# A change to a kernel

A Trainium2 kernel in Tile for eight cores. Each change is traced through the code before it is run; then its result is given, and at the end why.

## The inputs

From the reference program:

~~~python
D_MODEL = 2048
BATCH = 1
SEQ = 256
DEPTH = 1
CTX_LEN = 256
GRID_W = 64
Q_BLOCK = 128
ROPE_THETA = 10000.0
NORM_EPS = 1e-6
MLA_HEADS = 8
MLA_Q_LORA = 768
MLA_KV_LORA = 512
MLA_NOPE = 128
MLA_ROPE = 64
MLA_V = 128
GQA_HEADS = 8
GQA_KV_HEADS = 2
GQA_HEAD_DIM = 128
D_FF = 5632
CONV_W = 3
N_BRANCH = 2
KV_COLS = MLA_KV_LORA + MLA_ROPE + 2 * GQA_KV_HEADS * GQA_HEAD_DIM
Q_COLS = MLA_Q_LORA + GQA_HEADS * GQA_HEAD_DIM
GATE_COLS = N_BRANCH * D_MODEL
IN_COLS = KV_COLS + Q_COLS + GATE_COLS
KV_SPLITS = [MLA_KV_LORA, MLA_KV_LORA + MLA_ROPE, MLA_KV_LORA + MLA_ROPE + GQA_KV_HEADS * GQA_HEAD_DIM]
kernel_name = "hybrid_mla_gqa_convffn_dit_prefix"
_drawn_inputs = setup_float32
def setup_float32(seed: int = 0) -> dict:
    key = jax.random.key(0)
    ks = jax.random.split(key, 24)
    f32 = jnp.float32
    def nrm(k, shape, scale):
        return jax.random.normal(k, shape, f32) * scale
    def gain(k, shape):
        return 1.0 + 0.01 * jax.random.normal(k, shape, f32)
    L, D = DEPTH, D_MODEL
    return {
        "x": nrm(ks[0], (BATCH, SEQ, D), 1.0),
        "c": nrm(ks[1], (BATCH, D), 1.0),
        "ctx": nrm(ks[2], (BATCH, CTX_LEN, D), 1.0),
        "c_ctx": nrm(ks[3], (D,), 0.5),
        "w_ada": nrm(ks[4], (L, D, 6 * D), 0.5 * D ** -0.5),
        "b_ada": nrm(ks[5], (L, 6 * D), 0.01),
        "norm1_g": gain(ks[6], (L, D)),
        "w_in": nrm(ks[7], (L, D, IN_COLS), D ** -0.5),
        "mla_q_norm_g": gain(ks[8], (L, MLA_Q_LORA)),
        "w_q_up": nrm(ks[9], (L, MLA_Q_LORA, MLA_HEADS * (MLA_NOPE + MLA_ROPE)), MLA_Q_LORA ** -0.5),
        "mla_kv_norm_g": gain(ks[10], (L, MLA_KV_LORA)),
        "w_kv_up": nrm(ks[11], (L, MLA_KV_LORA, MLA_HEADS * (MLA_NOPE + MLA_V)), MLA_KV_LORA ** -0.5),
        "gqa_q_norm_g": gain(ks[12], (L, GQA_HEAD_DIM)),
        "gqa_k_norm_g": gain(ks[13], (L, GQA_HEAD_DIM)),
        "w_br_a": nrm(ks[14], (L, MLA_HEADS * MLA_V, D), (MLA_HEADS * MLA_V) ** -0.5),
        "w_br_b": nrm(ks[15], (L, GQA_HEADS * GQA_HEAD_DIM, D), (GQA_HEADS * GQA_HEAD_DIM) ** -0.5),
        "w_out": nrm(ks[16], (L, D, D), D ** -0.5),
        "norm2_g": gain(ks[17], (L, D)),
        "w_up": nrm(ks[18], (L, D, 2 * D_FF), D ** -0.5),
        "conv_w": nrm(ks[19], (L, CONV_W, 2 * D_FF), CONV_W ** -0.5),
        "conv_b": nrm(ks[20], (L, 2 * D_FF), 0.01),
        "w_down": nrm(ks[21], (L, D_FF, D), D_FF ** -0.5),
        "final_norm_g": gain(ks[22], (D,)),
    }
def setup_float32(seed=0):
    import zlib
    import numpy as np
    out = dict(_drawn_inputs(seed))
    spreads = {}
    factors = {'ctx': 4.397,
     'c_ctx': 3.467,
     'b_ada': 6.384,
     'norm1_g': 8.0,
     'mla_q_norm_g': 8.0,
     'w_q_up': 4.285,
     'mla_kv_norm_g': 8.0,
     'gqa_q_norm_g': 8.0,
     'gqa_k_norm_g': 8.0,
     'norm2_g': 8.0,
     'conv_b': 8.0,
     'final_norm_g': 5.664}
    for name, (base, spread) in spreads.items():
        noise = np.random.default_rng([zlib.crc32(name.encode()), seed]).standard_normal(out[name].shape)
        drawn = base * np.exp(spread * noise) if base else spread * noise
        out[name] = __import__('jax').numpy.asarray(drawn.astype(out[name].dtype))
    for name, factor in factors.items():
        out[name] = (out[name] * factor).astype(out[name].dtype)
    return out
def setup_inputs():
    return {k: jnp.asarray(v).astype(jnp.bfloat16) for k, v in setup_float32(0).items()}
~~~

## The kernel

This version passes the check below. Parts that the changes do not touch are left out, as marked.

~~~python
import numpy as np
import ml_dtypes
import concourse.bass as bass
import concourse.tile as tile
from concourse import mybir
F32 = mybir.dt.float32
BF = mybir.dt.bfloat16
H = mybir.dt.float16
I32 = mybir.dt.int32
ACT = mybir.ActivationFunctionType
ALU = mybir.AluOpType
AX = mybir.AxisListType
P = 128
EPS = 1e-6
RG = [list(range(8))]
def input_shard_spec():
    m = ("core_a", "core_b", "hbm")
    return {
        "ctx": (None, m, None),
        "c": (None, m),
        "c_ctx": (m,),
        "w_ada": (None, m, None),
# ... lines 23 to 30 left out
def _tables():
    t = np.arange(256)
    row, col = (t // 64).astype(np.float32), (t % 64).astype(np.float32)
    def cs(rot):
# ... lines 35 to 37 left out
        C = np.zeros((rot, 256), np.float32)
        S = np.zeros((rot, 256), np.float32)
        R = np.zeros((rot, rot), np.float32)
# ... lines 41 to 45 left out
                S[sl] = np.sin(ang)
            for i in range(q):
                R[a * 2 * q + i, a * 2 * q + q + i] = -1.0
                R[a * 2 * q + q + i, a * 2 * q + i] = 1.0
        return C, S, R
    Ca, Sa, Ra = cs(64)
    Cb, Sb, Rb = cs(128)
    def factors(C):
        rot = C.shape[0]
        A, B = np.ones((rot, 4), np.float32), np.ones((rot, 64), np.float32)
        A[:rot // 2], B[rot // 2:] = C[:rot // 2, ::64], C[rot // 2:, :64]
        return np.concatenate([A, B], 1)
    fa, ga, fb, gb = factors(Ca), factors(Sa), factors(Cb), factors(Sb)
    c2 = np.concatenate([fb, gb, np.concatenate([fa, ga], 0), np.concatenate([fa, fa], 0), np.concatenate([ga, ga], 0)], 1)
    return c2.astype(np.float16)
def kernel(tc, ins, outs):
    nc = tc.nc
    out = outs[0]
    c2d = nc.inline_tensor(_tables(), name="const_b")
    sy, ve, sc, pe, gp = nc.sync, nc.vector, nc.scalar, nc.tensor, nc.gpsimd
    r_sc = sc.partition_id()
    r_pe = pe.partition_id()
    r_ve = ve.partition_id()
    r_gp = gp.partition_id()
    from contextlib import ExitStack
    with ExitStack() as es:
        es.enter_context(tc.manual_schedule(engines={mybir.EngineType.SP, mybir.EngineType.PE, mybir.EngineType.Activation,
                                                       mybir.EngineType.Pool}))
        sb = es.enter_context(tc.tile_pool(name="sb", bufs=1))
        ps = es.enter_context(tc.tile_pool(name="ps", bufs=1, space=bass.MemoryType.PSUM))
        wk = es.enter_context(tc.tile_pool(name="wk", bufs=2))
        def T(shape, dt, name, tag=None):
            return sb.tile(shape, dt, name=name, tag=tag or name)
        def mm_bank(name="mmb"):
            return ps.tile([P, 512], F32, name=name, tag="mm", bufs=6)
        def tr_bank(dt, n, name="trb"):
            return ps.tile([P, n], dt, name=name, tag="tr", bufs=2)
        G1 = T([P, 8272], H, "G1")
        G2 = T([P, 6240], H, "G2")
        G3 = T([P, 4160], H, "G3")
        g_ada1 = T([P, 8, 64], H, "g_ada1")
        g_ada2 = T([P, 512], H, "g_ada2")
        def blk(G, lo, n):
            return G[:, lo:lo + 8 * n].rearrange("p (r f) -> p r f", r=8)
        g_xn = [blk(G1, 4096 * i, 512) for i in range(2)]
        g_y0, g_yp = [blk(G1, 0, 128), blk(G1, 1024, 128)], [blk(G1, 2048, 128), blk(G1, 3072, 64), blk(G1, 3584, 64)]
        g_f0, g_fp = [blk(G1, 4096, 128), blk(G1, 5120, 130)], [blk(G1, 6176, 128), blk(G1, 7200, 64), blk(G1, 7712, 70)]
        g_u = blk(G2, 0, 520)
        g_c = blk(G2, 4160, 260)
        g_m = [blk(G2, 2048 * i, 256) for i in range(2)]
        g_o = [blk(G3, 2048 * i, 256) for i in range(2)]
        g_x1 = [blk(G3, 0, 256), blk(G3, 2048, 260)]
        g_a2, g_a5, g_ag = blk(g_ada2, 0, 16), blk(g_ada2, 128, 32), blk(g_ada2, 384, 16)
        def dep(ins_, after):
            for a in after:
                tc.add_manual_dep(ins_.ins, a.ins.name, mybir.DependencyInfo(mybir.DependencyClass.Sync, mybir.DependencyReason.DATA),
                                  reason="queue order")
        held = {}
        def load(dst, src, after=(), eng=None):
            i = (eng or sy).dma_start(out=dst, in_=src)
            dep(i, list(after))
            return i
        c1 = T([P, 256], H, "c1")
        xr = T([P, 2, 512], BF, "xr")
        load(xr[:, 0, :], ins["x"][0, bass.ds(r_sc * 32, 32), :].rearrange("t (q f) -> (t q) f", q=4), eng=sc)
        sc.preload_act_table_set("natural_log_exp_and_others")
        cc_ = T([P, 2, 2], BF, "cc")
        wada_d = ins["w_ada"][0].rearrange("(p j) c -> p j c", j=2)
        adaw = []
        for ch in range(6):
            adaw.append(T([P, 2, 2048], BF, "adaw%d" % ch, tag=["A1", "A0"][ch]) if ch < 2 else None)
        def load_ada(ch, after=(), h=None):
            if adaw[ch] is None:
                adaw[ch] = T([P, 2, 2048], BF, "adaw%d" % ch, tag=["A1", "A0", "A2", "A3", "big5", "wg1"][ch])
            o, n = (0, 2048) if h is None else h if isinstance(h, tuple) else (h * 1024, 1024)
            return load(adaw[ch][:, :, o:o + n], wada_d[:, :, ch * 2048 + o:ch * 2048 + o + n], after)
        load_ada(1, (), (0, 1024))
        load(xr[:, 1, :], ins["ctx"][0].rearrange("t (q f) -> (t q) f", q=4))
        load(cc_[:, 0, :], ins["c"][0].rearrange("(p j) -> p j", j=2))
        load(cc_[:, 1, :], ins["c_ctx"][:].rearrange("(p j) -> p j", j=2))
        load_ada(1, (), (1024, 1024))
        load_ada(0)
        ident, ones = c1[:, 0:128], c1[:, 128:256]
        idb = T([P, P], BF, "idb")
        id32 = T([P, P], F32, "id32")
        blk32 = T([P, P], F32, "blk32")
        ve.memset(ident, 0.0)
        ve.memset(blk32[:], 1.0)
        ve.memset(ones, 1.0)
        gp.affine_select(out=ident, in_=ident, compare_op=ALU.not_equal, fill=1.0, base=0, pattern=[[-1, P]], channel_multiplier=1)
        b4 = blk32[:].rearrange("p (a b) -> p a b", b=4)
        gp.affine_select(out=b4, in_=b4, compare_op=ALU.is_ge, fill=0.0, base=0, pattern=[[-4, 32], [0, 4]], channel_multiplier=1)
        gp.affine_select(out=b4, in_=b4, compare_op=ALU.is_ge, fill=0.0, base=3, pattern=[[4, 32], [0, 4]], channel_multiplier=-1)
        ve.tensor_copy(idb[:], ident)
        ve.tensor_copy(id32[:], ident)
        v1 = T([112, P], BF, "v1")
        load(v1[0:96, :], ins["b_ada"][0].rearrange("(b p) -> b p", p=P))
# ... lines 143 to 159 left out
        es.enter_context(nc.allow_low_precision(reason="fp16 activations"))
        cm = tc.collective(replica_groups=RG, sems=24, shared_outs=[G1[:], G2[:], G3[:], g_ada1[:], g_ada2[:]])
        cc = es.enter_context(cm)
        sems = list(cc.sems)
        def gather(dst, src, i, a2a=False):
            kw = dict(rearrange="R p S f -> S p R f") if a2a else dict(repeat="R p f -> S p R f")
            if src.dtype == H:
                src, d32 = src.bitcast(F32), dst.bitcast(F32)
            else:
                d32 = dst
            inc = cc.remote_dma_broadcast_einops(d32, src, remote_sem=sems[i], **kw)
            cc.wait_inc(sems[i], inc, acquire=[dst])
        epst = T([P, 3], F32, "epst")
        for i, f in enumerate((1.0, 128.0, 192.0)):
            ve.memset(epst[:, i:i + 1], EPS * f)
        def rsqrt(dst, src, scale, kind=0):
            f = (1.0, 128.0, 192.0)[kind]
            sc.activation(dst, src, ACT.Ln, bias=epst[:, kind:kind + 1], scale=scale * f)
            sc.activation(dst, dst, ACT.Exp, scale=-0.5)
        def warm(n, rhs=None):
            pw = ps.tile([P, 512], F32, name="pw", tag="tr", bufs=2)
            for _ in range(n):
                pe.matmul(pw[:, 0:256], ident, c1[:, 0:256] if rhs is None else rhs, start=True, stop=True)
        rot = T([P, 3, 128], H, "rot")
        idg = ident.rearrange("p (a h q) -> p a h q", a=2, h=2)
        idk = c1[0:64, 0:64].rearrange("p (a h q) -> p a h q", a=2, h=2)
        og = rot[:, 0].rearrange("p (a h q) -> p a h q", a=2, h=2)
# ... lines 187 to 201 left out
        for v in (0, 1):
            sq = wk.tile([P, 512], H, name="sqx", tag="pp")
# ... lines 204 to 207 left out
        pss_ = tr_bank(F32, 512, "pss_")
        pe.matmul(pss_[:, 0:2], blk32[:], ss[:], start=True, stop=True)
        rsqrt(rs[:], pss_[:, 0:2], 1.0 / 2048)
        for v in range(2):
            ve.tensor_scalar_mul(dg[:, v, :], ident, rs[:, v:v + 1])
        for v in range(2):
            pxv = mm_bank("pxv")
            for b in range(4):
                pe.matmul(pxv[:, b * 128:(b + 1) * 128], xr[:, v, b * 128:(b + 1) * 128], dg[:, v, :], start=True, stop=True)
            px.append(pxv)
        for h in range(2):
            for v in range(2):
                o = xnt[:, h * 512:(h + 1) * 512].rearrange("p (q b v t) -> p v q b t", q=2, b=4, v=2)[:, v]
                i = px[v][:].rearrange("p (b t q) -> p q b t", b=4, q=4)[:, 2 * h:2 * h + 2]
                for q in range(2):
                    if v == 0:
                        ve.tensor_copy(o[:, q], i[:, q])
                    else:
                        sc.activation(o[:, q], i[:, q], ACT.Copy)
            if h == 0:
                gather(g_xn[0], xnt[:, 0:512], 0)
        sc.activation(ce[:], ccf, ACT.Exp, scale=-1.0)
        ve.tensor_scalar_add(ce[:], ce[:], 1.0)
# ... lines 231 to 235 left out
        ve.tensor_tensor(sct[:, :, 2:4].rearrange("p j v -> p v j"), cf[:], sct[:, :, 0:2].rearrange("p j v -> p v j"), ALU.subtract)
        pa = mm_bank("pa")
        for ch in (1, 0):
            for b in range(16):
# ... lines 240 to 246 left out
        ve.tensor_tensor(ada1[:].rearrange("p (b v) -> p b v", v=2), ada1f[:].rearrange("p (b v) -> p b v", v=2), pav[:, :, 1], ALU.add)
        gather(g_ada1[:], ada1[:], 2)
        gather(g_xn[1], xnt[:, 512:1024], 1)
        v1t = T([P, 112], F32, "v1t")
        pv = tr_bank(BF, 1024, "pv")
# ... lines 252 to 258 left out
        def vcol(n, i=0, k=1):
            w, o = voff[n]
            return vt[w][:, o + i:o + i + k]
# ... lines 262 to 266 left out
        load(c2[:], c2d[:])
        def expand(src, name):
            t = T([P, 256], H, name)
            gp.tensor_tensor(t[:].rearrange("p (r c) -> p r c", r=4), src[:, 0:4].unsqueeze(2).to_broadcast([P, 4, 64]),
                             src[:, 4:68].unsqueeze(1).to_broadcast([P, 4, 64]), ALU.mult)
            return t[:]
        load(wu[2][:], win[:, :, bass.ds(r_sp * 128 + 1856, 128)])
        vl = T([11, 4, P], BF, "vl")
        vn = T([18, P], BF, "vn")
        def load_vecs():
            a0 = r_sp * 704
            for m0, c0, n, w in ((0, 0, 5, 128), (6, 5632, 5, 128), (5, 640, 1, 64), (5, 5632 + 640, 1, 64)):
                p0 = 64 if c0 == 5632 + 640 else 0
                load(vl[m0:m0 + n, 0:3, p0:p0 + w], ins["conv_w"][0][:, bass.ds(a0 + c0, n * w)].rearrange("k (b p) -> b k p", p=w))
                load(vl[m0:m0 + n, 3, p0:p0 + w], ins["conv_b"][0][bass.ds(a0 + c0, n * w)].rearrange("(b p) -> b p", p=w))
            load(vn[0:16, :], ins["norm2_g"][0].rearrange("(b p) -> b p", p=P))
            load(vn[16:18, :], ins["final_norm_g"][:].rearrange("(b p) -> b p", p=P))
# ... lines 284 to 292 left out
        for j in range(16):
            gx = g_xn[j // 8].rearrange("p r (j v t) -> p j v r t", j=8, v=2)[:, j % 8]
            for v in (0, 1):
                o = z[:, j, 0:256] if v == 1 else z[:, j, 256:512]
                o = o.rearrange("p (r t) -> p r t", r=8)
                if v == 1 and j in (4, 7, 10, 13):
                    gp.tensor_scalar(o, gx[:, v], am[:, v, j:j + 1], am[:, v, 16 + j:17 + j], ALU.mult, ALU.add)
                elif v == 0 or j in (2, 14):
# ... lines 301 to 306 left out
        def stats(pstile, dstbuf):
            sq = wk.tile([P, 256], H, name="sq", tag="sq")
            sc.activation(sq[:], pstile[:, 0:256], ACT.Square)
            pt = tr_bank(F32, 512, "pst")
            for t in range(2):
                pe.matmul(pt[:, t:t + 1], sq[:, t * 128:(t + 1) * 128], ones[:, 0:1], start=True, stop=True)
            return ve.tensor_copy(dstbuf, pt[:, 0:2])
        ug = T([P, 3], F32, "ug")
        ve.tensor_copy(ug[:, 0:2], v2t[:, bass.ds(ve.snap((r_ve // 2) * 2 + voff["mla_kv_norm_g"][1]), 2)])
        ve.tensor_copy(ug[:, 2:3], v2t[:, bass.ds(ve.snap(r_ve + voff["mla_q_norm_g"][1]), 1)])
        su = T([P, 520], H, "su01")
        pus = [mm_bank("pu") for _ in range(2)]
        for j in range(16):
            for i in range(2):
                pe.matmul(pus[i][:, 0:256], wu[0][:, j, i * 128:(i + 1) * 128], z[:, j, bass.ds(half, 256)], start=j == 0, stop=j == 15)
        pc = mm_bank("pc")
        for j in range(16):
            if j == 2:
                for i in range(2):
                    ve.tensor_scalar_mul(su[:, i * 256:(i + 1) * 256], pus[i][:, 0:256], ug[:, i:i + 1])
                    done_u = stats(pus[i], su[:, 512 + 4 * i:516 + 4 * i].bitcast(F32))
                gather(g_u, su[:], 3)
            pe.matmul(pc[:, 0:256], wu[1][:, j, :], z[:, j, bass.ds(lat6, 256)], start=j == 0, stop=j == 15)
        pq = mm_bank("pq")
        suc = T([P, 260], H, "suc")
        for j in range(16):
            if j == 6:
                ve.tensor_scalar_mul(suc[:, 0:256], pc[:, 0:256], ug[:, 2:3])
                done_c = stats(pc, suc[:, 256:260].bitcast(F32))
                gather(g_c, suc[:], 4)
            pe.matmul(pq[:, 0:256], wu[2][:, j, :], z[:, j, 256:512], start=j == 0, stop=j == 15)
        wkv = T([P, 4, 256], BF, "wkv")
# ... lines 339 to 342 left out
        wbr = [T([P, 8, 256], BF, "wbr%d" % b) for b in range(2)]
        def load_g(b, lo, hi, after=()):
            return load(wg[b][:, lo:hi], win[:, lo:hi, bass.ds(r_sp * 256 + 2880 + 2048 * b, 256)], after)
        def load_br(b, after=()):
            return load(wbr[b][:], ins[("w_br_a", "w_br_b")[b]][0].rearrange("(j p) c -> p j c", p=P), after)
# ... lines 348 to 350 left out
        def tap(k, m):
            return vlt[:, 16 * k + m:16 * k + m + 1]
        def load_mid(after):
            load(wo[:], ins["w_out"][0].rearrange("(j p) c -> p j c", p=P), [after])
            load_ada(2, (), 1)
# ... lines 356 to 372 left out
        pr = tr_bank(F32, 512, "pr")
        pe.matmul(pr[:, 0:256], rotg, qg[:], start=True, stop=True)
        qbr = T([P, 256], H, "qbr")
        tmp = wk.tile([P, 256], F32, name="ropet", tag="f32t", bufs=4)
# ... lines 377 to 389 left out
        prg = tr_bank(F32, 512, "prg")
        pe.matmul(prg[:, 0:256], rotg, g_u[:, 5, bass.ds(kvp, 256)], start=True, stop=True)
        ve.tensor_tensor(qbr[:], qbr[:], tmp[:], ALU.add)
        t1 = wk.tile([P, 256], F32, name="ropet", tag="f32t", bufs=4)
        t2 = wk.tile([P, 256], F32, name="ropeu", tag="f32u")
# ... lines 395 to 398 left out
        def bcast_rk(o, name):
            pb = mm_bank(name)
            for t in range(4):
                pe.matmul(pb[:, t * 128:(t + 1) * 128], rkh[:, o + t:o + t + 1].to_broadcast([P, P]), ident, start=True, stop=True)
            return pb
        so = T([P, 2, 256], H, "so")
        vraw = T([P, 2, 256], H, "vraw")
        tq, kC, kS = [expand(c2[:, 136 + 68 * i:204 + 68 * i], n) for i, n in enumerate(("tq", "kC", "kS"))]
        wqr = T([P, 6, 128], BF, "wqr")
        gp.tensor_copy(wqr[:, :, 0:64], wq[:, :, 128:192])
# ... lines 409 to 414 left out
        rkb = T([P, 512], F32, "rkb")
        sc.activation(rkb[:], pbg[:], ACT.Copy)
        rkvb = T([P, 512], F32, "rkvb", tag="rbc")
        sc.activation(rkvb[:], pbk[:], ACT.Copy)
        def ckv(i, h=None):
            s = g_u[:, 2 * (i // 2):2 * (i // 2) + 2, (i % 2) * 256:(i % 2) * 256 + 256]
            return s if h is None else s[:, h]
# ... lines 422 to 431 left out
        pe.matmul(prk[:, 0:256], rotk, g_c[0:64, 7, 0:256], start=True, stop=True)
        pk = mm_bank("pk")
        for i in range(4):
            pe.matmul(pk[:].rearrange("p (h t) -> p h t", h=2), wkv[:, i, 0:128], ckv(i), start=i == 0, stop=i == 3)
        def row_max(pss, rscale, qt, nm, cols=None):
            mx = wk.tile([P, 1], F32, name="mx", tag="mx" + nm)
            if cols is None:
                ve.tensor_reduce(mx[:], pss[:], AX.X, ALU.max)
            else:
                ve.tensor_tensor_reduce(pss[:], pss[:], cols, 1.0, -3.0e38, ALU.mult, ALU.max, mx[:])
            ve.scalar_tensor_tensor(mx[:], mx[:], -1.0, rscale[:, qt:qt + 1], ALU.mult, ALU.mult)
            return mx
        def expo(pss, rscale, qt, nm, mx):
            pp = wk.tile([P, 512], H, name="pp", tag="pp" if nm == "a" else "ppb")
            sm = wk.tile([P, 1], F32, name="sm", tag="sm" + nm)
            return pp, sm, sc.activation(pp[:], pss[:], ACT.Exp, bias=mx[:], scale=rscale[:, qt:qt + 1], accum_out=sm[:])
        def inv(sm, nm):
            ve.reciprocal(sm[:], sm[:])
            di = wk.tile([P, 128], H, name="di", tag="di" + nm)
            ve.tensor_scalar_mul(di[:], ident, sm[:])
            return di
        def turn_mm(pp, di):
            pt = mm_bank("ppt")
            for kt in range(4):
                pe.matmul(pt[:, kt * 128:(kt + 1) * 128], pp[:, kt * 128:(kt + 1) * 128], di[:], start=True, stop=True)
            return pt
        def turn_cp(pT, pt, qt, on_act):
            o, i = pT[:, :, qt * 128:(qt + 1) * 128], pt[:].rearrange("p (k q) -> p k q", k=4)
            if on_act:
                sc.activation(o, i, ACT.Copy)
            else:
                ve.tensor_copy(o, i)
        def av(vtl, pT, osl):
            po = mm_bank("po")
            for kt in range(4):
                mm = pe.matmul(po[:, 0:256], vtl[:, kt, :], pT[:, kt, :], start=kt == 0, stop=kt == 3)
            ve.tensor_copy(osl, po[:, 0:256])
            return mm
        kp = T([P, 512], H, "kp")
        sc.activation(kp[:, 0:256], pd[:, 0:256], ACT.Copy)
        mxb = [row_max(sb_[qt], qbs, qt, "b", rkb[:]) for qt in range(2)]
        eb = [expo(sb_[qt], qbs, qt, "b", mxb[qt]) for qt in range(2)]
# ... lines 474 to 479 left out
        t1 = wk.tile([P, 256], F32, name="ropet", tag="f32t", bufs=4)
        t2 = wk.tile([P, 256], F32, name="ropeu", tag="f32u")
# ... lines 482 to 485 left out
        ve.tensor_tensor(kp[:, 256:512], t1[:], t2[:], ALU.add)
        pqn = mm_bank("pqn")
        for i in range(6):
            pe.matmul(pqn[:, 0:256], wq[:, i, 0:128], g_c[:, i, 0:256], start=i == 0, stop=i == 5)
        pvt = tr_bank(H, 1024, "pvt")
        for t in range(4):
            pe.transpose(pvt[:, t * 128:(t + 1) * 128], vraw[:, t // 2, (t % 2) * 128:(t % 2) * 128 + 128], ident)
        pqr = mm_bank("pqr")
        for i in range(6):
            pe.matmul(pqr[:, 0:256], wqr[:, i, :], g_c[:, i, 0:256], start=i == 0, stop=i == 5)
        gates = T([P, 2, 2, 256], H, "gates")
        def gate_steps():
            for m in range(2):
                for b in (1, 0):
                    pg = tr_bank(F32, 512, "pg")
                    for j in range(16):
                        pe.matmul(pg[:, 0:256], wg[b][:, j, m * 128:(m + 1) * 128], z[:, j, 256:512], start=j == 0, stop=j == 15)
                        if j == 15:
                            sc.activation(gates[:, b, m, :], pg[:, 0:256], ACT.Tanh, scale=0.5)
                        yield
        gsteps = gate_steps()
        def gate_mm(n):
            for _ in range(n):
                next(gsteps)
        gate_mm(4)
        qn = T([P, 256], H, "qn")
        sc.activation(qn[:], pqn[:, 0:256], ACT.Copy)
        vb = T([P, 4, 128], H, "vb")
        sc.activation(vb[:], pvt[:, 0:512].rearrange("p (k q) -> p k q", k=4), ACT.Copy)
        dib = [inv(eb[0][1], "b")]
        qp = T([P, 256], H, "qp")
# ... lines 517 to 519 left out
        for qt in range(2):
            pss = mm_bank("pssa")
            for n, (qq, kk) in enumerate(((qn, kn), (qp, kp))):
                pe.matmul(pss[:], qq[:, qt * 128:(qt + 1) * 128], kk[:], start=n == 0, stop=n == 1)
            sa_.append(pss)
        ptb = [turn_mm(eb[qt][0], dib[qt]) for qt in range(2)]
        pvv = mm_bank("pvv")
        for t in range(4):
            for i in range(4):
# ... lines 529 to 532 left out
        turn_cp(pTb, ptb[0], 0, False)
        turn_cp(pTb, ptb[1], 1, True)
        dia = [inv(ea[0][1], "a")]
        va = T([P, 4, 128], H, "va")
        ve.tensor_tensor(va[:], pvv[:].rearrange("p (t d) -> p t d", t=4), rkv.unsqueeze(2).to_broadcast([P, 4, 128]), ALU.mult)
        dia.append(inv(ea[1][1], "a"))
        pTa = T([P, 4, 256], H, "pTa")
        gate_mm(4)
        turn_cp(pTa, turn_mm(ea[0][0], dia[0]), 0, True)
        gate_mm(4)
        turn_cp(pTa, turn_mm(ea[1][0], dia[1]), 1, True)
        av(vb, pTb, so[:, 1, :])
        gather(g_o[1], so[:, 1, :], 5)
        gate_mm(3)
        load_mid(av(va, pTa, so[:, 0, :]))
        gather(g_o[0], so[:, 0, :], 6)
        sc.preload_act_table_set("exp_and_others")
        gate_mm(17)
        sm_ = T([P, 2, 256], H, "smrg")
        def br(b, m):
            pb = mm_bank("pbr")
            for h in range(8):
                pe.matmul(pb[:, 0:256], wbr[b][:, h, m * 128:(m + 1) * 128], g_o[b][:, h, :], start=h == 0, stop=h == 7)
            return pb
        done_m = []
        for m in range(2):
# ... lines 559 to 562 left out
            tb = wk.tile([P, 256], F32, name="tb", tag="f32u")
            ve.scalar_tensor_tensor(tb[:], gates[:, 1, m, :], 1.0, pb[:, 0:256], ALU.add, ALU.mult)
            pb = br(0, m)
            ta = wk.tile([P, 256], F32, name="ta", tag="f32t", bufs=4)
            ve.scalar_tensor_tensor(ta[:], gates[:, 0, m, :], 1.0, pb[:, 0:256], ALU.add, ALU.mult)
            done_m.append(ve.tensor_tensor(sm_[:, m, :], ta[:], tb[:], ALU.add))
            gather(g_m[m], sm_[:, m, :], 9 + m)
            if m == 0:
                load(xd[:], ins["x"][0].rearrange("(t p) d -> p t d", p=P)[:, :, bass.ds(r_sp * 256, 256)], done_m)
                load_ada(3, (), 0)
                load_ada(3, (), 1)
            else:
                load_ada(4, done_m[1:])
        late = T([P, 4096], F32, "late", tag="z")
        xT = late[:, 3072:3584].rearrange("p (m t) -> p m t", m=2)
        ada2 = T([P, 64], H, "ada2")
        def ada_steps(ch, pa2):
            for b in range(16):
                for jj in range(2):
                    held["ctl"] = pe.matmul(pa2[:, b:b + 1], adaw[ch][:, jj, b * 128:(b + 1) * 128], sct[:, jj, 0:1], start=jj == 0, stop=jj == 1)
                    yield
        def ada_chunk(ch):
            pa2 = tr_bank(F32, 512, "pa2")
            for _ in ada_steps(ch, pa2):
                pass
            return ada_copy(ch, pa2)
        def ada_copy(ch, pa2):
            return ve.tensor_copy(ada2[:, (ch - 2) * 16:(ch - 1) * 16], pa2[:, 0:16])
# ... lines 591 to 594 left out
        r2 = ve.snap(r_ve * 2)
        def ada_sum(lo, hi, g):
            ve.tensor_reduce(m2[:, lo:hi], g.rearrange("p r c -> p c r"), AX.X, ALU.add)
            ve.tensor_tensor(m2[:, lo:hi], m2[:, lo:hi], v1t[:, 32 + lo:32 + hi], ALU.add)
        ada_chunk(2)
        gather(g_a2, ada2[:, 0:16], 7)
        wupd = ins["w_up"][0].rearrange("(j p) c -> p j c", p=P)
        jorder = [2 * i for i in range(8)] + [2 * i + 1 for i in range(8)]
        wup = [T([P, 4, 1408], BF, "wup%d" % q, tag="A%d" % q) for q in range(4)]
        def rows(q):
            return slice(jorder[4 * q], jorder[4 * q + 3] + 1, 2)
        def load_a(q, after=(), h=None):
            o, n = (0, 4) if h is None else (2 * h, 2)
            r = slice(jorder[4 * q + o], jorder[4 * q + o + n - 1] + 1, 2)
            return load(wup[q][:, o:o + n, 0:704], wupd[:, r, bass.ds(r_sp * 704, 704)], after)
        def load_b(q, after=()):
            load(wup[q][:, :, 704:768], wupd[:, rows(q), bass.ds(r_sp * 704 + 5632 + 640, 64)], after)
            return load(wup[q][:, :, 768:1408], wupd[:, rows(q), bass.ds(r_sp * 704 + 5632, 640)])
        x1 = late[:, 2560:3072].rearrange("p (m t) -> p m t", m=2)
        sx = [T([P, 256], H, "sx0"), T([P, 260], H, "sx1")]
        sqx = []
        fgc = T([P, 2], BF, "fgc")
        def late_vectors():
# ... lines 618 to 628 left out
            ve.tensor_copy(fgc[:], pv[:, 80:82])
        po = [mm_bank("pwo") for m in range(2)]
        for jj in range(2):
            if jj == 1:
                late_vectors()
            for m in range(2):
                for R in range(8):
                    pe.matmul(po[m][:, 0:256], wo[:, 2 * R + jj, m * 128:(m + 1) * 128], g_m[jj][:, R, :],
                              start=R + jj == 0, stop=R == 7 and jj == 1)
        ada_sum(0, 16, g_a2)
        ve.tensor_scalar_mul(g12[:, 0, :], m2[:, 0:16][:, bass.ds(r2, 2)], 0.5)
        for m in range(2):
            ve.scalar_tensor_tensor(x1[:, m, :], po[m][:, 0:256], g12[:, 0, m:m + 1], xT[:, m, :], ALU.mult, ALU.add)
            sq = wk.tile([P, 256], H, name="sq", tag="sq")
# ... lines 643 to 645 left out
            if m == 0:
                gather(g_x1[0], sx[0][:], 11)
        ada_chunk(3)
        pt = tr_bank(F32, 512, "pts")
# ... lines 650 to 652 left out
        done_x = ve.tensor_copy(sx[1][:, 256:260].bitcast(F32), pt[:, 0:2])
        gather(g_x1[1], sx[1][:], 12)
        x1n = late[:, 3072:3584].rearrange("p (t d) -> p t d", t=2)
        pxn = mm_bank("pxn")
        for t in range(2):
            for m in range(2):
                pe.transpose(pxn[:, t * 256 + m * 128:t * 256 + m * 128 + 128], x1[:, m, t * 128:(t + 1) * 128], id32[:])
        sc.activation(x1n, pxn[:].rearrange("p (t d) -> p t d", t=2), ACT.Copy)
        pfg = mm_bank("pfg")
        for t in range(2):
            pe.matmul(pfg[:, t * 128:(t + 1) * 128], fgc[:, t:t + 1].to_broadcast([P, P]), idb[:], start=True, stop=True)
        fgb = late[:, 2048:2304]
        sc.activation(fgb, pfg[:, 0:256], ACT.Copy)
        ada_chunk(4)
        done_a = held["ctl"]
        gather(g_a5, ada2[:, 16:48], 8)
        warm(14)
        load_a(0, [done_a], 0)
# ... lines 671 to 689 left out
        sc.activation(r2h[:], r2n[:], ACT.Exp, scale=-0.5)
        pb2 = mm_bank("pb2")
        for t in range(2):
            pe.matmul(pb2[:, t * 128:(t + 1) * 128], r2h[:, t:t + 1].to_broadcast([P, P]), ident, start=True, stop=True)
        ada_sum(16, 48, g_a5)
        ve.scalar_tensor_tensor(a2[:], m2[:, 32:48], 1.0, vcol("norm2_g", 0, 16), ALU.add, ALU.mult)
# ... lines 696 to 698 left out
        def shift(n):
            j = jorder[n]
            if n == 1:
                ve.tensor_scalar(z2[:, j, :], zts[n][:], a2[:, j:j + 1], sh2[:, j:j + 1], ALU.mult, ALU.add)
            else:
                sc.activation(z2[:, j, :], zts[n][:], ACT.Identity, bias=sh2[:, j:j + 1], scale=a2[:, j:j + 1])
        for n, j in enumerate(jorder):
            zts.append(wk.tile([P, 256], F32, name="zt", tag="f32t", bufs=4))
# ... lines 707 to 709 left out
        def conv_a(m, pu):
            t1 = wk.tile([P, 256], F32, name="cv", tag="f32t", bufs=4)
            o = t1[:]
            c = [tap(k, m) for k in range(4)]
            sc.activation(o, pu[:, 0:256], ACT.Identity, bias=c[3], scale=c[1])
            ve.scalar_tensor_tensor(o[:, 1:256], pu[:, 0:255], c[0], o[:, 1:256], ALU.mult, ALU.add)
            ve.scalar_tensor_tensor(o[:, 0:255], pu[:, 1:256], c[2], o[:, 0:255], ALU.mult, ALU.add)
            return o
        def conv_b(m, o):
            if m <= 5:
                a = late[:, m * 256:m * 256 + 256]
                n = 128 if m < 5 else 64
                sc.activation(a[0:n, :], o[0:n, :], ACT.Tanh, scale=0.5)
                ve.scalar_tensor_tensor(a[0:n, :], a[0:n, :], 1.0, o[0:n, :], ALU.add, ALU.mult)
                abuf[m] = a
                if m == 5:
                    b = wk.tile([64, 256], F32, name="cvb", tag="cvb", bufs=1)
                    sc.activation(b[:], o[64:128, :], ACT.Copy)
                    ve.tensor_tensor(hT[0:64, 5, :], a[0:64, :], b[:], ALU.mult)
            else:
                (ve if m == 10 else gp).tensor_tensor(hT[:, m - 6, :], abuf[m - 6], o, ALU.mult)
        sc.preload_act_table_set("exp_and_others")
        banks = {}
        def up(ms, n0, n1):
            for n in range(n0, n1):
                for m in ms:
                    if m not in banks:
                        banks[m] = tr_bank(F32, 512, "pup") if m in (6, 7) else mm_bank("pup")
                    pe.matmul(banks[m][:, 0:256], wup[n // 4][:, n % 4, m * 128:(m + 1) * 128], z2[:, jorder[n], :], start=n == 0, stop=n == 15)
        up(range(5), 0, 16)
        up(range(5, 8), 0, 8)
        up([8], 0, 8)
        up(range(5, 9), 8, 12)
        up(range(5, 8), 12, 16)
        up([8], 12, 16)
        up([9], 0, 16)
        up([10], 0, 16)
        prev_o = None
        for m in range(11):
            o = conv_a(m, banks[m])
            if m > 0:
                conv_b(m - 1, prev_o)
            prev_o = o
        conv_b(10, prev_o)
        syb = T([P, 2, 2048], H, "syb", tag="big5")
        ks = (5, 0, 1, 2, 3, 4)
        def down(o, k, cols, tt):
            pe.matmul(o, hT[:, k, tt * 128:(tt + 1) * 128], cols(wdt[k]), start=k == ks[0], stop=k == ks[-1])
        def quarter(c, lo=0, hi=8):
            return lambda w: w.rearrange("p (d q f) -> p q d f", d=8, q=4)[:, c, lo:hi]
        sy0 = [syb[:, 0, h * 1024:(h + 1) * 1024].rearrange("p (d f) -> p d f", d=8) for h in range(2)]
        py = [mm_bank("py") for c in range(4)]
        for k in ks[:4]:
            for c in range(4):
                down(py[c][:], k, quarter(c), 0)
        for c in range(4):
            for k in ks[4:]:
                down(py[c][:], k, quarter(c), 0)
            dst, src = sy0[c // 2][:, :, (c % 2) * 64:(c % 2) * 64 + 64], py[c][:].rearrange("p (d f) -> p d f", d=8)
            if c % 2:
                ve.tensor_copy(dst, src)
                gather(g_y0[c // 2], sy0[c // 2], (13, 23)[c // 2], a2a=True)
            else:
                sc.activation(dst, src, ACT.Copy)
        ada_chunk(5)
        gather(g_ag, ada2[:, 48:64], 17)
        sc.preload_act_table_set("natural_log_exp_and_others")
        syp = [syb[:, 1, o:o + n].rearrange("p (d f) -> p d f", d=8) for o, n in ((0, 1024), (1024, 512), (1536, 512))]
        g2b = late[:, 2304:2560]
        sf0 = [late[:, o:o + n].bitcast(H) for o, n in ((3584, 64), (3648, 65))]
        sfp = [late[:, o:o + n].bitcast(H) for o, n in ((3714, 64), (3778, 32), (3810, 35))]
        x2 = late[:, 2560:3072].rearrange("p (t d) -> p t d", t=2)
        y0 = late[:, 1536:1792]
        y4 = late[:, 0:512].bitcast(H).rearrange("p (r f) -> p r f", r=4)
        y2 = late[:, 512:768].bitcast(H).rearrange("p (r f) -> p r f", r=2)
        g2h = T([P, 2], H, "g2h")
        for h in range(2):
            w = slice(h * 128, h * 128 + 128)
            ve.tensor_tensor(y4[:, :, w], g_y0[h][:, 0:4], g_y0[h][:, 4:8], ALU.add)
            ve.tensor_tensor(y2[:, :, w], y4[:, 0:2, w], y4[:, 2:4, w], ALU.add)
            ve.tensor_tensor(y0[:, w], y2[:, 0, w], y2[:, 1, w], ALU.add)
            if h == 0:
                ada_sum(48, 64, g_ag)
                ve.tensor_scalar_mul(g2h[:], m2[:, 48:64][:, bass.ds(r2, 2)], 0.5)
        def square(tt, lo, hi, acc):
            sq = wk.tile([P, 256], H, name="sq", tag="sq")
            sc.activation(sq[:, lo:hi], x2[:, tt, lo:hi], ACT.Square, accum_out=acc.bitcast(F32))
        for c in range(4):
            p1 = mm_bank("py")
            if c < 3:
                for n, k in enumerate(ks):
                    if c == 1 and n == 5:
                        pg2 = mm_bank("pg2")
                        for t in range(2):
                            pe.matmul(pg2[:, t * 128:(t + 1) * 128], g2h[:, t:t + 1].to_broadcast([P, P]), ident, start=True, stop=True)
                        sc.activation(g2b, pg2[:, 0:256], ACT.Copy)
                    down(p1[:], k, quarter(c), 1)
                dst = syp[0][:, :, c * 64:(c + 1) * 64] if c < 2 else syp[1]
                src = p1[:].rearrange("p (d f) -> p d f", d=8)
                sc.activation(dst, src, ACT.Copy)
                if c == 1:
                    gather(g_yp[0], syp[0], 14, a2a=True)
                if c == 2:
                    hs = ((0, 128), (128, 256))
                    for lo, hi in hs:
                        ve.tensor_tensor(x2[:, 0, lo:hi], y0[:, lo:hi], g2b[:, lo:hi], ALU.mult)
                    for lo, hi in hs:
                        ve.tensor_tensor(x2[:, 0, lo:hi], x2[:, 0, lo:hi], x1n[:, 0, lo:hi], ALU.add)
                    for h, (lo, hi) in enumerate(hs):
                        ve.tensor_tensor(sf0[h][:, 0:128], x2[:, 0, lo:hi], fgb[:, lo:hi], ALU.mult)
                    gather(g_f0[0], sf0[0], 15)
                    gather(g_yp[1], syp[1], 18, a2a=True)
                    square(0, 0, 256, sf0[1][:, 128:130])
                    gather(g_f0[1], sf0[1], 22)
            else:
                for i, (lo, hi) in enumerate(((0, 4), (4, 6), (6, 8))):
                    p = p1 if i == 0 else mm_bank("py")
                    n = (hi - lo) * 64
                    for k in ks:
                        down(p[:, 0:n], k, quarter(c, lo, hi), 1)
                    dst, src = syp[2][:, lo:hi], p[:, 0:n].rearrange("p (d f) -> p d f", f=64)
                    if i == 1:
                        sc.activation(dst, src, ACT.Copy)
                    else:
                        ve.tensor_copy(dst, src)
                gather(g_yp[2], syp[2], 19, a2a=True)
        ofb = T([P, 2, 2048], BF, "ofb", tag="wg1")
        def row_scale(g):
            rf = wk.tile([P, 1], F32, name="rf", tag="rf")
            ve.tensor_reduce(rf[:], g, AX.XY, ALU.add)
            return rf
        def store(tt, lo, hi, rf, pieces, on_act=()):
            of = ofb[:, tt].rearrange("p (r d) -> p r d", r=8)
            c0 = 0
            for n, (g, w) in enumerate(pieces):
                if n in on_act:
                    sc.activation(of[:, lo:hi, c0:c0 + w], g[:, lo:hi, 0:w], ACT.Copy, scale=rf[:])
                else:
                    ve.tensor_scalar_mul(of[:, lo:hi, c0:c0 + w], g[:, lo:hi, 0:w], rf[:])
                c0 += w
            sy.dma_start(out=out[0, tt * 128:(tt + 1) * 128, lo * 256:hi * 256], in_=ofb[:, tt, lo * 256:hi * 256])
        cuts = (0, 128, 192, 256)
        pzs = []
        def collect(i):
            pzs.append(mm_bank("pz"))
            for R in range(8):
                pe.matmul(pzs[i][:, 0:cuts[i + 1] - cuts[i]], ident, g_yp[i][:, R, :], start=R == 0, stop=R == 7)
        def res(i, step):
            lo, hi = cuts[i], cuts[i + 1]
            o = x2[:, 1, lo:hi]
            if step == 0:
                ve.tensor_tensor(o, pzs[i][:, 0:hi - lo], g2b[:, lo:hi], ALU.mult)
            elif step == 1:
                ve.tensor_tensor(o, o, x1n[:, 1, lo:hi], ALU.add)
                square(1, lo, hi, sfp[2][:, 64 + 2 * i:66 + 2 * i])
            else:
                ve.tensor_tensor(sfp[i][:, 0:hi - lo], o, fgb[:, lo:hi], ALU.mult)
                gather(g_fp[i], sfp[i], (16, 20, 21)[i])
        collect(0)
        warm(4)
        collect(1)
        collect(2)
        p0 = ((g_f0[0], 128), (g_f0[1], 128))
        for i, step in ((0, 0), (0, 1), (0, 2), (1, 0), (3, 0), (1, 1), (1, 2), (2, 0), (2, 1), (2, 2), (3, 1)):
            if i < 3:
                res(i, step)
            elif step == 0:
                rf0 = row_scale(g_f0[1][:, :, 128:130].bitcast(F32))
                rsqrt(rf0[:], rf0[:], 1.0 / 2048)
            else:
                store(0, 0, 4, rf0, p0, (0, ))
        store(0, 4, 8, rf0, p0)
        rf1 = row_scale(g_fp[2][:, :, 64:70].bitcast(F32))
        rsqrt(rf1[:], rf1[:], 1.0 / 2048)
        p1 = [(g_fp[i], cuts[i + 1] - cuts[i]) for i in range(3)]
        for lo in range(0, 8, 2):
            store(1, lo, lo + 2, rf1, p1, (1, ))
~~~

## The check

Each version is built for the chip and then run in the instruction-level simulator with its race detector on. The run must end, and the outputs must be finite and agree with the reference within bounds. A version can fail by a data race, a semaphore race, a deadlock, NaN or inf, wrong values, a read of memory that it has not written, or a refusal by the build. The simulator fills memory that was never written with NaN and refuses most reads of bytes that still belong to an earlier tile. Tile gives a tile its slot at its first write; tiles of one tag take their slots in the order in which the code first writes them, while other ready work may be reordered; a deadlock over slots is found when the kernel is built. The race detector takes semaphore waits and drains, with what follows from them, as order. Queue order serves between TensorE's matmuls and transposes, except in the row-tile case below; on another engine it does not order a compute instruction's write after an earlier compute instruction's read, whatever the distance. It also counts as data races, when nothing orders them, two engines on one PSUM bank and 32-partition quadrant, reads included; two matmuls from different row tiles of one tiling mode into one bank and quadrant; and two Pool instructions in which different Q7 cores both read or both write the same 16 partitions, the cores being counted from each operand's start partition. A wait on an engine's compute instruction covers its earlier compute instructions. Most reads of SBUF or PSUM bytes last written under another tensor's name are refused, padding included.

## Change 1, to the kernel above

~~~diff
--- before.py
+++ after.py
@@ -88,8 +88,8 @@
         def blk(G, lo, n):
             return G[:, lo:lo + 8 * n].rearrange("p (r f) -> p r f", r=8)
         g_xn = [blk(G1, 4096 * i, 512) for i in range(2)]
-        g_y0, g_yp = [blk(G1, 0, 128), blk(G1, 1024, 128)], [blk(G1, 2048, 128), blk(G1, 3072, 64), blk(G1, 3584, 64)]
-        g_f0, g_fp = [blk(G1, 4096, 128), blk(G1, 5120, 130)], [blk(G1, 6176, 128), blk(G1, 7200, 64), blk(G1, 7712, 70)]
+        g_y0, g_yp = [blk(G1, 0, 128), blk(G1, 1024, 128)], [blk(G1, 2048, 128), blk(G1, 3072, 96), blk(G1, 3840, 32)]
+        g_f0, g_fp = [blk(G1, 4096, 128), blk(G1, 5120, 130)], [blk(G1, 6176, 128), blk(G1, 7200, 96), blk(G1, 7968, 38)]
         g_u = blk(G2, 0, 520)
         g_c = blk(G2, 4160, 260)
         g_m = [blk(G2, 2048 * i, 256) for i in range(2)]
@@ -755,8 +755,8 @@
         ks = (5, 0, 1, 2, 3, 4)
         def down(o, k, cols, tt):
             pe.matmul(o, hT[:, k, tt * 128:(tt + 1) * 128], cols(wdt[k]), start=k == ks[0], stop=k == ks[-1])
-        def quarter(c, lo=0, hi=8):
-            return lambda w: w.rearrange("p (d q f) -> p q d f", d=8, q=4)[:, c, lo:hi]
+        def quarter(c):
+            return lambda w: w.rearrange("p (d q f) -> p q d f", d=8, q=4)[:, c]
         sy0 = [syb[:, 0, h * 1024:(h + 1) * 1024].rearrange("p (d f) -> p d f", d=8) for h in range(2)]
         py = [mm_bank("py") for c in range(4)]
         for k in ks[:4]:
@@ -774,10 +774,10 @@
         ada_chunk(5)
         gather(g_ag, ada2[:, 48:64], 17)
         sc.preload_act_table_set("natural_log_exp_and_others")
-        syp = [syb[:, 1, o:o + n].rearrange("p (d f) -> p d f", d=8) for o, n in ((0, 1024), (1024, 512), (1536, 512))]
+        syp = [syb[:, 1, o:o + n].rearrange("p (d f) -> p d f", d=8) for o, n in ((0, 1024), (1024, 768), (1792, 256))]
         g2b = late[:, 2304:2560]
         sf0 = [late[:, o:o + n].bitcast(H) for o, n in ((3584, 64), (3648, 65))]
-        sfp = [late[:, o:o + n].bitcast(H) for o, n in ((3714, 64), (3778, 32), (3810, 35))]
+        sfp = [late[:, o:o + n].bitcast(H) for o, n in ((3714, 64), (3778, 48), (3826, 19))]
         x2 = late[:, 2560:3072].rearrange("p (t d) -> p t d", t=2)
         y0 = late[:, 1536:1792]
         y4 = late[:, 0:512].bitcast(H).rearrange("p (r f) -> p r f", r=4)
@@ -794,45 +794,40 @@
         def square(tt, lo, hi, acc):
             sq = wk.tile([P, 256], H, name="sq", tag="sq")
             sc.activation(sq[:, lo:hi], x2[:, tt, lo:hi], ACT.Square, accum_out=acc.bitcast(F32))
-        for c in range(4):
-            p1 = mm_bank("py")
-            if c < 3:
-                for n, k in enumerate(ks):
-                    if c == 1 and n == 5:
-                        pg2 = mm_bank("pg2")
-                        for t in range(2):
-                            pe.matmul(pg2[:, t * 128:(t + 1) * 128], g2h[:, t:t + 1].to_broadcast([P, P]), ident, start=True, stop=True)
-                        sc.activation(g2b, pg2[:, 0:256], ACT.Copy)
-                    down(p1[:], k, quarter(c), 1)
-                dst = syp[0][:, :, c * 64:(c + 1) * 64] if c < 2 else syp[1]
-                src = p1[:].rearrange("p (d f) -> p d f", d=8)
+        def columns(lo, hi, d0=0, d1=8):
+            return lambda w: w.rearrange("p (d f) -> p d f", d=8)[:, d0:d1, lo:hi]
+        parts = ((0, 0, 64, 0, 8), (0, 64, 128, 0, 8), (1, 128, 224, 0, 4), (1, 128, 224, 4, 8), (2, 224, 256, 0, 4), (2, 224, 256, 4, 8))
+        for c, (i, lo, hi, d0, d1) in enumerate(parts):
+            p = mm_bank("py")
+            m = (hi - lo) * (d1 - d0)
+            for n, k in enumerate(ks):
+                if c == 1 and n == 5:
+                    pg2 = mm_bank("pg2")
+                    for t in range(2):
+                        pe.matmul(pg2[:, t * 128:(t + 1) * 128], g2h[:, t:t + 1].to_broadcast([P, P]), ident, start=True, stop=True)
+                    sc.activation(g2b, pg2[:, 0:256], ACT.Copy)
+                down(p[:, 0:m], k, columns(lo, hi, d0, d1), 1)
+            o = (0, 128, 224)[i]
+            dst, src = syp[i][:, d0:d1, lo - o:hi - o], p[:, 0:m].rearrange("p (d f) -> p d f", f=hi - lo)
+            if c in (0, 1, 2, 4):
                 sc.activation(dst, src, ACT.Copy)
-                if c == 1:
-                    gather(g_yp[0], syp[0], 14, a2a=True)
-                if c == 2:
-                    hs = ((0, 128), (128, 256))
-                    for lo, hi in hs:
-                        ve.tensor_tensor(x2[:, 0, lo:hi], y0[:, lo:hi], g2b[:, lo:hi], ALU.mult)
-                    for lo, hi in hs:
-                        ve.tensor_tensor(x2[:, 0, lo:hi], x2[:, 0, lo:hi], x1n[:, 0, lo:hi], ALU.add)
-                    for h, (lo, hi) in enumerate(hs):
-                        ve.tensor_tensor(sf0[h][:, 0:128], x2[:, 0, lo:hi], fgb[:, lo:hi], ALU.mult)
-                    gather(g_f0[0], sf0[0], 15)
-                    gather(g_yp[1], syp[1], 18, a2a=True)
-                    square(0, 0, 256, sf0[1][:, 128:130])
-                    gather(g_f0[1], sf0[1], 22)
-            else:
-                for i, (lo, hi) in enumerate(((0, 4), (4, 6), (6, 8))):
-                    p = p1 if i == 0 else mm_bank("py")
-                    n = (hi - lo) * 64
-                    for k in ks:
-                        down(p[:, 0:n], k, quarter(c, lo, hi), 1)
-                    dst, src = syp[2][:, lo:hi], p[:, 0:n].rearrange("p (d f) -> p d f", f=64)
-                    if i == 1:
-                        sc.activation(dst, src, ACT.Copy)
-                    else:
-                        ve.tensor_copy(dst, src)
-                gather(g_yp[2], syp[2], 19, a2a=True)
+            if c == 2:
+                hs = ((0, 128), (128, 256))
+                for lo, hi in hs:
+                    ve.tensor_tensor(x2[:, 0, lo:hi], y0[:, lo:hi], g2b[:, lo:hi], ALU.mult)
+                for lo, hi in hs:
+                    ve.tensor_tensor(x2[:, 0, lo:hi], x2[:, 0, lo:hi], x1n[:, 0, lo:hi], ALU.add)
+                for h, (lo, hi) in enumerate(hs):
+                    ve.tensor_tensor(sf0[h][:, 0:128], x2[:, 0, lo:hi], fgb[:, lo:hi], ALU.mult)
+                gather(g_f0[0], sf0[0], 15)
+                gather(g_f0[0], sf0[0], 15)
+            if c in (3, 5):
+                ve.tensor_copy(dst, src)
+            if c in (1, 3, 5):
+                gather(g_yp[i], syp[i], (14, 18, 19)[i], a2a=True)
+            if c == 3:
+                square(0, 0, 256, sf0[1][:, 128:130])
+                gather(g_f0[1], sf0[1], 22)
         ofb = T([P, 2, 2048], BF, "ofb", tag="wg1")
         def row_scale(g):
             rf = wk.tile([P, 1], F32, name="rf", tag="rf")
@@ -848,7 +843,7 @@
                     ve.tensor_scalar_mul(of[:, lo:hi, c0:c0 + w], g[:, lo:hi, 0:w], rf[:])
                 c0 += w
             sy.dma_start(out=out[0, tt * 128:(tt + 1) * 128, lo * 256:hi * 256], in_=ofb[:, tt, lo * 256:hi * 256])
-        cuts = (0, 128, 192, 256)
+        cuts = (0, 128, 224, 256)
         pzs = []
         def collect(i):
             pzs.append(mm_bank("pz"))
@@ -861,7 +856,7 @@
                 ve.tensor_tensor(o, pzs[i][:, 0:hi - lo], g2b[:, lo:hi], ALU.mult)
             elif step == 1:
                 ve.tensor_tensor(o, o, x1n[:, 1, lo:hi], ALU.add)
-                square(1, lo, hi, sfp[2][:, 64 + 2 * i:66 + 2 * i])
+                square(1, lo, hi, sfp[2][:, 32 + 2 * i:34 + 2 * i])
             else:
                 ve.tensor_tensor(sfp[i][:, 0:hi - lo], o, fgb[:, lo:hi], ALU.mult)
                 gather(g_fp[i], sfp[i], (16, 20, 21)[i])
@@ -879,8 +874,8 @@
             else:
                 store(0, 0, 4, rf0, p0, (0, ))
         store(0, 4, 8, rf0, p0)
-        rf1 = row_scale(g_fp[2][:, :, 64:70].bitcast(F32))
+        rf1 = row_scale(g_fp[2][:, :, 32:38].bitcast(F32))
         rsqrt(rf1[:], rf1[:], 1.0 / 2048)
         p1 = [(g_fp[i], cuts[i + 1] - cuts[i]) for i in range(3)]
-        for lo in range(0, 8, 2):
-            store(1, lo, lo + 2, rf1, p1, (1, ))
+        for lo, hi in ((0, 2), (2, 5), (5, 8)):
+            store(1, lo, hi, rf1, p1, (1, ))
~~~

### Trace

1. The hunks, in order.
- `g_yp[1]`, `g_yp[2]`, `g_fp[1]` and `g_fp[2]` get widths 96, 32, 96 and 38, and `g_yp[2]` and `g_fp[2]` new offsets in G1.
- `quarter` loses `lo, hi`.
- `syp` is recut to 1024, 768 and 256, and `sfp` to 64, 48 and 19 F32 words.
- The loop over `c` in 4 becomes a loop over six `parts`. It uses tag "mm" and semaphores 14, 15, 18, 19 and 22, and the line `gather(g_f0[0], sf0[0], 15)` stands twice.
- `cuts` becomes (0, 128, 224, 256).
- The sums of squares move to `sfp[2][:, 32:38]`, and `row_scale` follows.
- The last stores cover ranks (0, 2), (2, 5) and (5, 8).

2. G1 layout. `g_yp`: 2048+1024 = 3072, 3072+8*96 = 3840, 3840+8*32 = 4096, which is where `g_f0` starts. `g_fp`: 6176+1024 = 7200, 7200+768 = 7968, 7968+8*38 = 8272, which is exactly the width of `G1 = T([P, 8272], H, "G1")`. There is no overlap and no overrun. Each width is even, so the F32 bitcast in `gather` divides (96 to 48, 32 to 16, 38 to 19).

3. Send buffers. `syp` ends at 1792+256 = 2048 halves. `sfp` ends at 3826+19 = 3845 of 4096 F32 words in `late`, and starts after `sf0` (3648+65 = 3713). `sfp[2]` has 38 halves: data in 0:32 and sums at 32:34, 34:36 and 36:38 for i = 0, 1, 2. All three `square` calls (step 1) precede `res(2, 2)`, which sends that buffer, so no unwritten byte is sent. Half offset 32 is 64 bytes into the buffer and keeps F32 alignment.

4. The loop by hand.
- c=0: (0, 0, 64, 0, 8), m = 64*8 = 512, one bank; `syp[0][:, 0:8, 0:64]`.
- c=1: same m, columns 64:128 of `syp[0]`; at n=5 `pg2` is written in its own bank, after the first write of `p`.
- c=2: (1, 128, 224, 0, 4), m = 96*4 = 384; `o` = 128, so `syp[1][:, 0:4, 0:96]`.
- c=3: the same for ranks 4:8.
- c=4 and c=5: m = 32*4 = 128, `syp[2]`, ranks 0:4 and 4:8.

Every column 0..255 of every rank is computed once, and each `syp[i]` is full before its `gather` at c = 1, 3 and 5. The start and stop flags follow `ks`, and each group has a bank tile of its own, so `first_mm` clears no neighbour's bits.

5. Can "mm" with six slots deadlock? First writes run py x4, p(c0), p(c1), pg2, p(c2) to p(c5), then three pz. Every bank is read by one ACT or VectorE copy that follows its matmuls. The VectorE copy at c=3 stands behind the x2 work, which needs `y0`, `g2b` and `x1n`. `g2b` comes from `pg2`, written in c=1. `y0` comes from gathers 13 and 23, sent before. None waits for a later matmul, so no cycle closes.

6. Do other cores read the new layout consistently? `collect(i)` uses `cuts[i + 1] - cuts[i]` = 128, 96, 32, matching `g_yp`. `store` uses widths 128, 96 and 32 from `g_fp`, with `g_fp[2]` sliced 0:32, so its sums stay out of the output. The rank ranges cover 0..7 once, and the copies are ordinary SBUF operands.

7. Now the doubled line. At c=2:
`gather(g_f0[0], sf0[0], 15)`
`gather(g_f0[0], sf0[0], 15)`
Each call runs `inc = cc.remote_dma_broadcast_einops(d32, src, remote_sem=sems[i], **kw)` and then `cc.wait_inc(sems[i], inc, acquire=[dst])`. All eight cores execute both, so on each receiver `sems[15]` gets two rounds of eight senders. In the kernel before the change every index, 0 to 23, has one round only.

8. Is the first round's wait tied to first-round increments? The first wait wants one round's count on `sems[15]`. Take receiver C, with sender A fast and sender B slow. A's second broadcast raises the same semaphore with increments of the same kind. If nothing holds A's second broadcast until C has B's first, C's count can reach the first target from A's first and second increments while B's data is absent. The Trainium skill's DMA page describes this for two DMAs in flight on one semaphore: a later DMA's early completions fill the count of an earlier one. It asks for one semaphore per in-flight slot.

9. Does the first wait on A hold A's second send? Suppose it does. A's wait then shows that every sender's first data reached A. It does not show that B's data reached C: B's broadcast lands at each receiver separately. C's first wait is therefore still open to A's second increments. No printed line between the two calls makes A hear from C. The suspicion stands under either placement of the wait.

10. Is there a data fault besides? Both rounds write the same bytes of `g_f0[0]` on C from the same `sf0[0]`. The DMA page says that two DMAs through one engine are not ordered in their writes, so A's two writes to C's block have no order from the queue. That is also a write-write race on SBUF. The bytes are equal, so values would stay right: `sf0[0]` is not rewritten between the calls, and `store(0, ...)` reads `g_f0[0]` after both waits.

11. Remaining semaphores. 14, 18, 19, 22, 16, 20 and 21 are used once each in the changed part, and the other printed gathers do not reuse them. `sems=24` covers index 23. `square(0, 0, 256, sf0[1][:, 128:130])` precedes gather 22 in the code, so that buffer is full when sent.

12. Weighing. Layout, shapes, banks and coverage all close. The fault is the repeated gather on semaphore 15: a wait that increments of two rounds can meet, whatever the schedule. The unordered double write of `g_f0[0]` goes with it and could be named instead. As the repeated wait cannot tell its increments apart on any receiver, the forecast is a semaphore race, with a data race second.

Verdict before the run: it fails with a semaphore race (chance of passing: 5 in 100).

### Result

The version failed with a data race.

~~~text
concourse.bass_interp.WorkerRaceCondition: Worker process crashed during simulation: 1 (exit code 1), 2 (exit code 1), 3 (exit code 1), 4 (exit code 1), 5 (exit code 1), 6 (exit code 1), 7 (exit code 1), 8 (exit code 1)
Worker 1 raised bass_rust.RaceCondition: Multi-core race on G1_113: prior op issued by core 1, current op issued by core 1 (detected on core 0)
WRITE(G1_113) without proper synchronization with prior op WRITE(G1_113) that updates collective_15_88 to 8, but this WRITE only waited on collective_15_88 >= 0.
Prior Instruction I-1558 :  PL RemoteDMABroadcastHostgenTriggerAnt wait:S[DVE_88]>=184 out=[dt.float32@G1_113_set+2048:[[4136, 128], [1, 512]]] in=[dt.float32@late_875_set+3584:[[4096, 128], [1, 64]]] contiguous_bytes=256 remote_sem=116 remote_sem_name=collective_15_88 local_sem_update=SyncUpdate(sync_type='semaphore', id=139, ant_name='DMAHOSTGEN2_88', update_mode='sem-add-imm', update_value=16, update_reg=None) src_stride_d=0 src_stride_i=262144 src_stride_j=0 dst_stride_s=256 dst_stride_i=262144 dst_stride_j=0 dim_i=128 dim_j=1 dst_shared=False cce=0 cce_dtype=0 replica_group_size=8 port_pe [cut]
Current Instruction I-1560 :  PL RemoteDMABroadcastHostgenTriggerAnt wait:S[DMAHOSTGEN2_88]>=80 out=[dt.float32@G1_113_set+2048:[[4136, 128], [1, 512]]] in=[dt.float32@late_875_set+3584:[[4096, 128], [1, 64]]] contiguous_bytes=256 remote_sem=116 remote_sem_name=collective_15_88 local_sem_update=SyncUpdate(sync_type='semaphore', id=140, ant_name='DMAHOSTGEN3_88', update_mode='sem-add-imm', update_value=16, update_reg=None) src_stride_d=0 src_stride_i=262144 src_stride_j=0 dst_stride_s=256 dst_stride_i=262144 dst_stride_j=0 dim_i=128 dim_j=1 dst_shared=False cce=0 cce_dtype=0 replica_group_size= [cut]
Prior Instruction Traceback:
File "kernel.py", line 822, in kernel
gather(g_f0[0], sf0[0], 15)
File "kernel.py", line 170, in gather
inc = cc.remote_dma_broadcast_einops(d32, src, remote_sem=sems[i], **kw)
~~~

## Trying a fix

Step 10 found this fault, the double write of `g_f0[0]`. I-1558 and I-1560, both traced to `gather(g_f0[0], sf0[0], 15)`, write `G1_113_set+2048`, the start of `g_f0[0]`: 4096 halves are 2048 words. The second waited only for `collective_15_88 >= 0`. One of the two equal lines has to go.

~~~diff
--- before.py
+++ after.py
@@ -821,5 +821,4 @@
                     ve.tensor_tensor(sf0[h][:, 0:128], x2[:, 0, lo:hi], fgb[:, lo:hi], ALU.mult)
                 gather(g_f0[0], sf0[0], 15)
-                gather(g_f0[0], sf0[0], 15)
             if c in (3, 5):
                 ve.tensor_copy(dst, src)
~~~

With one send left, `g_f0[0]` gets one write from each sender and semaphore 15 one round of 16, so neither race has a second party. `sf0[0]` is still sent once after its write. The recut layout, the six parts and the final stores have not been shown clean, because the race stopped the run at c=2; recounting their offsets, banks and widths closes. Only an order hidden in left-out lines remains as a risk. Chance of passing: 88 in 100.

The patched version passed the check.

The pass confirms that the doubled send was the fault, and with it the recut layout, banks and coverage, in the simulator; the patched version was not run on a chip. The patch cures the fault, adds no order and gives up nothing of the change but the repeated line. "both traced to" overstates: the printed traceback belongs to I-1558 alone, and it is the equal source and target that tie I-1560 to the doubled line.

## Why change 1 failed

The rule that decides the case comes from the message: a write by a second instruction, as I-1560 is here, onto bytes that an earlier remote write fills must be ordered after that write has landed, by a wait for its count or by what follows from such a wait. `cc.wait_inc` between the calls, as written without `block_collective=True`, executes nothing. It holds this core's later accesses to `dst`, but it does not show that this core's data reached a peer. Before the change `g_f0[0]` was sent once, so no second write needed that order.

No printed line rewrites `sf0[0]` between or after the sends, so both writes carry equal bytes. The first printed reader, `store(0, 0, 4, rf0, p0, (0, ))`, comes after both declared counts. On a chip (not run) nothing would be harmed; only the checker objects.

The trace in hindsight. Step 12 went wrong. It ranked a semaphore race first and the double write of `g_f0[0]` second, though step 10 had already named the pair the message reports.

The ground for that ranking, step 8's "Is the first round's wait tied to first-round increments?" and step 9's "C's first wait", is a wait for the first round's count between the calls, which the message neither shows nor rules out. `cc.wait_inc(sems[i], inc, acquire=[dst])` itself runs none.

Step 9's "A's wait then shows that every sender's first data reached A" also clashes with step 8, by which another sender's second increments could fill A's count. Step 5 is loose on one point: the three pz banks are read by the VectorE multiply in `res`, not by a copy, and no cycle follows from that. The deciding steps that hold are 2, 4, 7 in its single use of indices 0 to 23, and 10.

To carry over. When a change repeats a push to the same remote buffer, check first whether anything orders the second write after the landing of the first; the sender's own count for the first push does not. Before naming a semaphore race between two rounds, find a wait for the first round's count alone.
